# PEER gate one-hot build regrouped from four to eight tokens, with buffer tags shared anew and the first expert phase reordered

A Trainium2 kernel in Tile, reviewed for correctness before it was run.

## The reference

~~~python
import math
import jax, jax.numpy as jnp
from jax import lax
import numpy as np
D_MODEL = 1024
BATCH = 1
SEQ = 256
DEPTH = 2
D_MIX = D_MODEL
ATT_HEADS = 8
ATT_HD = 64
D_ATT = ATT_HEADS * ATT_HD
D_CONV = 256
CONV_GROUPS = 4
CONV_K = 31
D_RNN = 256
RNN_BLOCKS = 4
RNN_BD = D_RNN // RNN_BLOCKS
RNN_CONV_K = 4
RG_C = 8.0
Q_BLOCK = 128
EPS = 1e-6
Q0, Q1 = 0, D_ATT
K0, K1 = Q1, Q1 + D_ATT
V0, V1 = K1, K1 + D_ATT
F0, F1 = V1, V1 + ATT_HEADS
C0, C1 = F1, F1 + 2 * D_CONV
R0, R1 = C1, C1 + D_RNN
G0, G1 = R1, R1 + D_RNN
N_IN = G1
PEER_HEADS = 8
N_KEYS = 128
N_EXPERTS = N_KEYS * N_KEYS
D_KEY = 256
D_HALF = D_KEY // 2
TOPK = 16
TOK_CHUNK = 128
kernel_name = "hymba_fox_conformer_rglru_peer"
def rms_norm(x, g):
    xf = x.astype(jnp.float32)
    y = xf * lax.rsqrt(jnp.mean(xf * xf, axis=-1, keepdims=True) + EPS)
    return (y * g.astype(jnp.float32)).astype(x.dtype)
def layer_norm(x, g, b):
    xf = x.astype(jnp.float32)
    mu = jnp.mean(xf, axis=-1, keepdims=True)
    var = jnp.mean(jnp.square(xf - mu), axis=-1, keepdims=True)
    y = (xf - mu) * lax.rsqrt(var + EPS)
    return (y * g.astype(jnp.float32) + b.astype(jnp.float32)).astype(x.dtype)
def causal_dwconv(x, w, b):
    k = w.shape[0]
    y = lax.conv_general_dilated(
        x, w[:, None, :], window_strides=(1,), padding=[(k - 1, 0)],
        dimension_numbers=("NWC", "WIO", "NWC"), feature_group_count=x.shape[-1])
    return y + b
def forgetting_attention(q, k, v, log_f):
    b, s, h, hd = q.shape
    nb = s // Q_BLOCK
    scale = 1.0 / math.sqrt(hd)
    cum = jnp.cumsum(log_f.astype(jnp.float32), axis=1).transpose(0, 2, 1)
    q = q.transpose(0, 2, 1, 3)
    k = k.transpose(0, 2, 1, 3)
    v = v.transpose(0, 2, 1, 3)
    qb = q.reshape(b, h, nb, Q_BLOCK, hd).transpose(2, 0, 1, 3, 4)
    cb = cum.reshape(b, h, nb, Q_BLOCK).transpose(2, 0, 1, 3)
    kpos = jnp.arange(s)
    def one_block(args):
        qi, ci, blk = args
        qpos = blk * Q_BLOCK + jnp.arange(Q_BLOCK)
        logits = jnp.einsum("bhqd,bhkd->bhqk", qi, k).astype(jnp.float32) * scale
        logits = logits + ci[..., :, None] - cum[:, :, None, :]
        logits = jnp.where(kpos[None, :] <= qpos[:, None], logits, -jnp.inf)
        p = jax.nn.softmax(logits, axis=-1)
        return jnp.einsum("bhqk,bhkd->bhqd", p.astype(v.dtype), v)
    o = lax.map(one_block, (qb, cb, jnp.arange(nb)))
    return o.transpose(1, 0, 3, 2, 4).reshape(b, s, h * hd)
def conformer_conv(u, w_dw, b_dw, ln_g, ln_b):
    a, gate = u[..., :D_CONV], u[..., D_CONV:]
    y = a * jax.nn.sigmoid(gate)
    y = causal_dwconv(y, w_dw, b_dw)
    y = layer_norm(y, ln_g, ln_b)
    return jax.nn.silu(y)
def _lin_combine(c1, c2):
    a1, b1 = c1
    a2, b2 = c2
    return a1 * a2, a2 * b1 + b2
def rglru_block(xr, gate_in, conv_w, conv_b, w_r, b_r, w_i, b_i, lam):
    xr = causal_dwconv(xr, conv_w, conv_b)
    b, s, c = xr.shape
    xh = xr.reshape(b, s, RNN_BLOCKS, RNN_BD)
    r = jax.nn.sigmoid(jnp.einsum("bshi,hij->bshj", xh, w_r).reshape(b, s, c) + b_r)
    i = jax.nn.sigmoid(jnp.einsum("bshi,hij->bshj", xh, w_i).reshape(b, s, c) + b_i)
    log_a = -RG_C * r.astype(jnp.float32) * jax.nn.softplus(-lam.astype(jnp.float32))
    a = jnp.exp(log_a)
    mult = jnp.sqrt(-jnp.expm1(2.0 * log_a))
    bterm = mult * (i * xr).astype(jnp.float32)
    _, hs = lax.associative_scan(_lin_combine, (a, bterm), axis=1)
    return hs.astype(xr.dtype) * jax.nn.gelu(gate_in)
def peer(xn, wq, k1, k2, u_tab, v_tab):
    b, s, d = xn.shape
    t = b * s
    xt = xn.reshape(t, d)
    q = (xt @ wq).reshape(t, PEER_HEADS, D_KEY)
    q1, q2 = q[..., :D_HALF], q[..., D_HALF:]
    s1 = jnp.einsum("thd,hnd->thn", q1, k1).astype(jnp.float32)
    s2 = jnp.einsum("thd,hnd->thn", q2, k2).astype(jnp.float32)
    v1, i1 = lax.top_k(s1, TOPK)
    v2, i2 = lax.top_k(s2, TOPK)
    cand = (v1[..., :, None] + v2[..., None, :]).reshape(t, PEER_HEADS, TOPK * TOPK)
    sv, ci = lax.top_k(cand, TOPK)
    e1 = jnp.take_along_axis(i1, ci // TOPK, axis=-1)
    e2 = jnp.take_along_axis(i2, ci % TOPK, axis=-1)
    nc = t // TOK_CHUNK
    experts = (e1 * N_KEYS + e2).reshape(nc, TOK_CHUNK, PEER_HEADS * TOPK)
    gates = jax.nn.softmax(sv, axis=-1).astype(xn.dtype).reshape(nc, TOK_CHUNK, PEER_HEADS * TOPK)
    xc = xt.reshape(nc, TOK_CHUNK, d)
    def chunk(args):
        xi, ei, gi = args
        hid = jax.nn.gelu(jnp.einsum("td,tkd->tk", xi, u_tab[ei]))
        return jnp.einsum("tk,tkd->td", gi * hid, v_tab[ei])
    out = lax.map(chunk, (xc, experts, gates))
    return out.reshape(b, s, d)
def setup_inputs(seed: int = 0) -> dict:
    key = jax.random.key(seed)
    ks = jax.random.split(key, 26)
    L, D = DEPTH, D_MODEL
    nrm = jax.random.normal
    u_lr = jax.random.uniform(ks[14], (L, D_RNN), minval=0.9, maxval=0.999)
    p_lr = u_lr ** (1.0 / RG_C)
    lam = jnp.log(p_lr) - jnp.log1p(-p_lr)
    return {
        "x": nrm(ks[0], (BATCH, SEQ, D), jnp.float32),
        "norm1_g": 1.0 + 0.01 * nrm(ks[1], (L, D)),
        "w_in": nrm(ks[2], (L, D, N_IN)) * D ** -0.5,
        "b_forget": jax.random.uniform(ks[3], (L, ATT_HEADS), minval=1.0, maxval=5.0),
        "conv_dw_w": nrm(ks[4], (L, CONV_K, D_CONV)) * CONV_K ** -0.5,
        "conv_dw_b": 0.01 * nrm(ks[5], (L, D_CONV)),
        "conv_ln_g": 1.0 + 0.01 * nrm(ks[6], (L, D_CONV)),
        "conv_ln_b": 0.01 * nrm(ks[7], (L, D_CONV)),
        "rg_conv_w": nrm(ks[8], (L, RNN_CONV_K, D_RNN)) * RNN_CONV_K ** -0.5,
        "rg_conv_b": 0.01 * nrm(ks[9], (L, D_RNN)),
        "rg_w_r": nrm(ks[10], (L, RNN_BLOCKS, RNN_BD, RNN_BD)) * RNN_BD ** -0.5,
        "rg_b_r": 0.01 * nrm(ks[11], (L, D_RNN)),
        "rg_w_i": nrm(ks[12], (L, RNN_BLOCKS, RNN_BD, RNN_BD)) * RNN_BD ** -0.5,
        "rg_b_i": 0.01 * nrm(ks[13], (L, D_RNN)),
        "rg_lambda": lam,
        "w_out": nrm(ks[15], (L, D_MIX, D)) * D_MIX ** -0.5,
        "norm2_g": 1.0 + 0.01 * nrm(ks[16], (L, D)),
        "peer_wq": nrm(ks[17], (L, D, PEER_HEADS * D_KEY)) * D ** -0.5,
        "peer_k1": nrm(ks[18], (L, PEER_HEADS, N_KEYS, D_HALF)) * D_HALF ** -0.5,
        "peer_k2": nrm(ks[19], (L, PEER_HEADS, N_KEYS, D_HALF)) * D_HALF ** -0.5,
        "peer_u": nrm(ks[20], (L, N_EXPERTS, D)) * D ** -0.5,
        "peer_v": nrm(ks[21], (L, N_EXPERTS, D)) * 0.5 * PEER_HEADS ** -0.5,
        "final_g": 1.0 + 0.01 * nrm(ks[22], (D,)),
    }
def reference(x, norm1_g, w_in, b_forget, conv_dw_w, conv_dw_b, conv_ln_g, conv_ln_b,
              rg_conv_w, rg_conv_b, rg_w_r, rg_b_r, rg_w_i, rg_b_i, rg_lambda, w_out,
              norm2_g, peer_wq, peer_k1, peer_k2, peer_u, peer_v, final_g):
    b, s, _ = x.shape
    for l in range(DEPTH):
        h = rms_norm(x, norm1_g[l])
        proj = h @ w_in[l]
        q = proj[..., Q0:Q1].reshape(b, s, ATT_HEADS, ATT_HD)
        k = proj[..., K0:K1].reshape(b, s, ATT_HEADS, ATT_HD)
        v = proj[..., V0:V1].reshape(b, s, ATT_HEADS, ATT_HD)
        log_f = jax.nn.log_sigmoid((proj[..., F0:F1] + b_forget[l]).astype(jnp.float32))
        y_att = forgetting_attention(q, k, v, log_f)
        y_conv = conformer_conv(proj[..., C0:C1], conv_dw_w[l], conv_dw_b[l],
                                conv_ln_g[l], conv_ln_b[l])
        y_rnn = rglru_block(proj[..., R0:R1], proj[..., G0:G1], rg_conv_w[l], rg_conv_b[l],
                            rg_w_r[l], rg_b_r[l], rg_w_i[l], rg_b_i[l], rg_lambda[l])
        mixed = jnp.concatenate([y_att, y_conv.astype(x.dtype), y_rnn.astype(x.dtype)], axis=-1)
        x = x + mixed @ w_out[l]
        h2 = rms_norm(x, norm2_g[l])
        x = x + peer(h2, peer_wq[l], peer_k1[l], peer_k2[l], peer_u[l], peer_v[l])
    return rms_norm(x, final_g)
_drawn_inputs = setup_inputs
def setup_inputs(seed=0):
    import zlib
    import numpy as np
    out = dict(_drawn_inputs(seed))
    spreads = {}
    factors = {'norm1_g': 4.322,
     'conv_dw_b': 13.341,
     'conv_ln_g': 32.892,
     'conv_ln_b': 32.79,
     'rg_b_r': 25.73,
     'rg_b_i': 8.0,
     'norm2_g': 27.541,
     'final_g': 32.083,
     'rg_conv_b': 2.955}
    for name, (base, spread) in spreads.items():
        noise = np.random.default_rng([zlib.crc32(name.encode()), seed]).standard_normal(out[name].shape)
        drawn = base * np.exp(spread * noise) if base else spread * noise
        out[name] = __import__('jax').numpy.asarray(drawn.astype(out[name].dtype))
    for name, factor in factors.items():
        out[name] = (out[name] * factor).astype(out[name].dtype)
    return out
~~~

## The kernel before

This version passed the check below.

Parts that the change does not touch are left out, as marked.

~~~python
from contextlib import ExitStack
import concourse.bass as bass
import concourse.tile as tile
from concourse import mybir
from concourse._compat import with_exitstack
F32 = mybir.dt.float32
F32R = mybir.dt.float32r
BF16 = mybir.dt.bfloat16
F16 = mybir.dt.float16
U32 = mybir.dt.uint32
AF = mybir.ActivationFunctionType
ALU = mybir.AluOpType
AX = mybir.AxisListType
PSUM = bass.MemoryType.PSUM
P = 128
T = 256
D = 1024
KT = D // P
DEPTH = 2
EPS = 1e-6
NEG = -1.0e30
TINY = -3.0e38
GS = 2.0 ** 14
NV = 264
PG1, PG2, PCW, PCB, PLG, PLB, PRW, PRB, PBR, PBI, PLAM, PWR, PWI, PBF = (
    0, 8, 16, 78, 80, 82, 84, 92, 94, 96, 98, 100, 356, 612)
PW = 628
CID, CMASK, CTRI, CIO, CKS, CKB, CA, CB, CNH, CSM, CEP = (
    0, 128, 256, 512, 640, 648, 656, 657, 658, 659, 660)
CSEL = 661
TG = 32
TD = T - TG
NG = P // TG
CW = CSEL + TG
NX = P * P
TRUNK = ("R Q0 C1 C0 t7 t4 t8 c K0 t1 g L0 Q1 L1 K1 P0 Q2 L2 L3 t1 G t10 P1 t2 t6 W0 P2 K2 S P3 L4 L5 W1 Q3 "
         "t7 K3 P4 P5 W2 W3 t4 W4 L6 t12 L7 W5 t99 N P6 P7 W6 W7")
@with_exitstack
def hymba_peer_kernel(
    ctx: ExitStack,
    tc: tile.TileContext,
    x_in: bass.AP,
    cst_in: bass.AP,
    par_in: bass.AP,
    ws_in: bass.AP,
    wv_in: bass.AP,
    wo_in: bass.AP,
    wq_in: bass.AP,
    kt_in: bass.AP,
    u_in: bass.AP,
    v_in: bass.AP,
    ur_in: bass.AP,
    g1_in: bass.AP,
    g2_in: bass.AP,
    fg_in: bass.AP,
    out: bass.AP,
    depth=DEPTH,
    J1=36,
    ORDER=TRUNK,
    WORDER=(6, 7, 3, 0, 4, 1, 2, 5),
    TAIL=2,
    NRAW=3,
    NACT=3,
    NSPL=3,
    HG=4,
    QT=1,
    EARLY=1,
    QLEAD=2,
    WARM=12,
    NROW=3,
    GLEAD=4,
    GTAIL=12,
):
    nc = tc.nc
    V, S, G, TE = nc.vector, nc.scalar, nc.gpsimd, nc.tensor
    one = ctx.enter_context(tc.tile_pool(name="one", bufs=1))
    dr_p = ctx.enter_context(tc.tile_pool(name="dr", bufs=1, space=bass.MemoryType.DRAM))
    xd = [dr_p.tile([P, D], F32, name=f"xd{i}") for i in range(2)]
    raw_p = ctx.enter_context(tc.tile_pool(name="raw", bufs=NRAW))
    spl_p = ctx.enter_context(tc.tile_pool(name="spl", bufs=NSPL))
    psa = ctx.enter_context(tc.tile_pool(name="psa", bufs=4, space=PSUM))
    psb = ctx.enter_context(tc.tile_pool(name="psb", bufs=4, space=PSUM))
    sm_p = ctx.enter_context(tc.tile_pool(name="sm", bufs=2))
    def bank():
        return psa.tile([P, 512], F32, tag="a", name="bank")
    def bankb():
        return psb.tile([P, 512], F32, tag="b", name="bankb")
    cst = one.tile([P, CW], F32, name="cst")
    ident = cst[:, CID:CID + P]
    tri = cst[:, CTRI:CTRI + 2 * P]
    iota = cst[:, CIO:CIO + P]
    iota16 = cst[:, CIO:CIO + 16]
    XH = one.tile([P, KT, T], F32R, name="XH")
    XL = one.tile([P, KT, T], F32R, name="XL")
    ab = one.tile([P, P * TD], F32, name="ab")
    ab3 = ab.rearrange("p (n t) -> p n t", t=TD)
    SB = P * TD - 16384
    vr_in = v_in.rearrange("l a b d -> (l a b) d")
    iota_h = one.tile([P, P], F16, name="iota_h")
    iota_4 = one.tile([P, P, 4], F16, name="iota_4")
    iota_r = one.tile([P, 16, 16], F16, name="iota_r")
    identb = one.tile([P, P], BF16, name="identb")
    causalb = one.tile([P, P], BF16, name="causalb")
    def carve(off, *shape):
        n = 1
        for s in shape:
            n *= s
        a = ab[:, off:off + n]
        if len(shape) == 2:
            a = a.rearrange("p (a b) -> p a b", b=shape[1])
        elif len(shape) == 3:
            a = a.rearrange("p (a b c) -> p a b c", b=shape[1], c=shape[2])
        return a
    def load_gain(src, slot):
        gb = carve((2 + slot) * D, D)
        nc.sync.dma_start(out=gb, in_=src.unsqueeze(0).to_broadcast([P, D]))
        return gb
    x = [carve(i * D, D) for i in range(2)]
    nc.sync.dma_start(out=x[0], in_=x_in[0:P, :])
    gb = load_gain(g1_in[0], 0)
    nc.sync.dma_start(out=cst, in_=cst_in)
    nc.sync.dma_start(out=x[1], in_=x_in[P:T, :])
    def narrow_constants():
        V.tensor_copy(out=identb, in_=ident)
        V.tensor_copy(out=causalb, in_=cst[:, CMASK:CMASK + P])
        V.tensor_copy(out=iota_h, in_=iota)
        V.tensor_copy(out=iota_4, in_=iota.unsqueeze(2).to_broadcast([P, P, 4]))
        V.tensor_copy(out=iota_r, in_=iota16.unsqueeze(2).to_broadcast([P, 16, 16]))
    warm = carve(7 * D, 256).bitcast(BF16)
    V.memset(warm, 0.0)
    b = bankb()
    for _ in range(WARM):
        TE.matmul(out=b, lhsT=warm[:, 0:P], rhs=warm, start=True, stop=True)
    def load(src, w=D):
        with tc.high_priority(offset=0):
            r = raw_p.tile([P, w], F32, tag="raw", name="raw")
            nc.sync.dma_start(out=r, in_=src)
        return r
    last_lo = [None]
    def split(r, w=D, after=None):
        hi = spl_p.tile([P, w], F32R, tag="hi", name="hi")
        lo = spl_p.tile([P, w], F32R, tag="lo", name="lo")
        with ExitStack() as es:
            if after:
                for ins in after:
                    es.enter_context(tc.issue_after(ins.ins))
            else:
                es.enter_context(tc.high_priority(offset=0))
            S.activation(out=hi, in_=r, func=AF.Copy)
            last_lo[0] = V.tensor_tensor(out=lo, in0=r, in1=hi.bitcast(F32), op=ALU.subtract)
        return hi, lo
    def fixed_weight(src, ps, ready=None, n=T):
        hi, lo = ready or split(load(src))
        hi = hi.rearrange("p (k n) -> p k n", n=P)
        lo = lo.rearrange("p (k n) -> p k n", n=P)
# ... lines 156 to 160 left out
    def small(shape, tag, dt=F32):
        return sm_p.tile(shape, dt, tag=tag, name=tag)
# ... lines 163 to 168 left out
    def add_rows(tt, ps, gb):
        parts = []
        xg = carve((5 + tt) * D, D)
        for dh in range(2):
            xs = x[tt][:, dh * 512:(dh + 1) * 512]
            if ps is not None:
                V.tensor_tensor(out=xs, in0=xs, in1=ps[2 * tt + dh], op=ALU.add)
            a = small([P, 1], f"sq{dh}")
            S.activation(out=carve(7 * D + 512 * dh, 512), in_=xs, func=AF.Square,
                         scale=float(D) ** -0.5, accum_out=a)
            parts.append(a)
        def times_gain(dh):
            sl = slice(dh * 512, (dh + 1) * 512)
            V.tensor_tensor(out=xg[:, sl], in0=x[tt][:, sl], in1=gb[:, sl], op=ALU.mult)
        if ps is not None:
            times_gain(0)
        r, first = row_scale(tt, parts)
        if ps is None:
            times_gain(0)
        with tc.issue_after(first.ins):
            times_gain(1)
        return r, xg, first
# ... lines 191 to 195 left out
    def norm_heads(ps, gb):
        a = norm_head(0, ps, gb)
        if ps is None:
            with tc.issue_after(a[2].ins):
                b = norm_head(1, ps, gb)
        else:
            b = norm_head(1, ps, gb)
        return a[:2], b[:2]
    def norm_tail(tt, xg, dg):
        for kp in range(2):
# ... lines 206 to 210 left out
            h = XH[:, 4 * kp:4 * kp + 4, tt * P:(tt + 1) * P]
            bv = b.rearrange("p (k t) -> p k t", t=P)
            last = (S.activation(out=h, in_=bv, func=AF.Copy),
                    V.tensor_tensor(out=XL[:, 4 * kp:4 * kp + 4, tt * P:(tt + 1) * P], in0=bv,
                                    in1=h.bitcast(F32), op=ALU.subtract))
        return last
    def accumulate(pr, steps, tail):
        n = len(steps)
        def one_half(m, st, tt, dhs=(0, 1)):
            (ah, al), (hi, lo) = st
# ... lines 221 to 238 left out
    def accumulate_turned(ot, steps, tail, finish):
        n = len(steps)
        def block(m, st, d):
            chl, (hi, lo) = st
            w = slice(d * P, (d + 1) * P)
            TE.matmul(out=ot[d][:, 0:2 * TD], lhsT=hi[:, w],
                      rhs=chl.rearrange("p s t -> p (s t)"), start=(m == 0), stop=False)
            TE.matmul(out=ot[d][:, 0:TD], lhsT=lo[:, w], rhs=chl[:, 0, :], start=False,
                      stop=(m == n - 1))
        for m in range(n - tail):
# ... lines 249 to 256 left out
    def log1p_exp_neg_abs(dst, z, n, tag):
# ... lines 258 to 260 left out
        S.activation(out=e, in_=z, func=AF.Abs)
        S.activation(out=e, in_=e, func=AF.Tanh, scale=0.125)
        V.tensor_scalar(out=s, in0=e, scalar1=1.0, scalar2=None, op0=ALU.add)
        V.reciprocal(out=s, in_=s)
# ... lines 265 to 277 left out
    def trunk(l, mx_p, prev, gb):
        wv0 = load(wv_in[l, 0], 4 * NV)
        par = sm_p.tile([P, PW], F32, name="par", bufs=1)
        nc.sync.dma_start(out=par, in_=par_in[l])
        o = 8 * D
        MH = mx_p.tile([P, KT, T], F32R, name="MH")
        ML = mx_p.tile([P, KT, T], F32R, name="ML")
# ... lines 285 to 300 left out
        SL = carve(o, T); o += T
        PP = [carve(o + 384 * i, 384) for i in range(8)]; o += 8 * 384
        PTt = [carve(o + 384 * i, 384) for i in range(8)]; o += 8 * 384
        mean_c = carve(o, P); o += P
        def store_mixed(k, src):
            S.activation(out=MH[:, k, :], in_=src, func=AF.Copy)
            V.tensor_tensor(out=ML[:, k, :], in0=src, in1=MH[:, k, :].bitcast(F32),
                            op=ALU.subtract)
        def proj(i):
# ... lines 310 to 315 left out
        gb2 = load_gain(g2_in[l], 1)
        pv = [bankb() for _ in range(4)]
        wsp = []
        def value(i, tt):
# ... lines 320 to 331 left out
        def value_weights(i, after=None):
            wsp.append(split(load(wv_in[l, i], 4 * NV) if i else wv0, 4 * NV, after))
        if prev is not None:
            value_weights(0)
        head = norm_heads(prev, gb)
        for tt in range(2):
            done = norm_tail(tt, *head[tt])
            if prev is None and tt == 0:
                value_weights(0, done)
            value(0, tt)
            value_weights(1 + tt, done)
        if l == 0:
            with tc.issue_after(done[1].ins):
                narrow_constants()
        for i in range(1, 4):
# ... lines 347 to 350 left out
        for tt in range(2):
            S.activation(out=vsb[:, tt, 0:NV], in_=pv[2 * tt][:, 0:NV], func=AF.Copy)
            S.activation(out=vsb[:, tt, NV:512], in_=pv[2 * tt + 1][:, 0:512 - NV], func=AF.Copy)
        z = small([P, 34], "z")
        lf = small([P, 34], "lf")
# ... lines 356 to 372 left out
        def cums():
# ... lines 374 to 377 left out
            for h in range(0, 8, HG):
                S.activation(out=qT[64:80, h:h + HG, :],
                             in_=cumT.unsqueeze(1).to_broadcast([16, HG, T]), func=AF.Identity,
                             scale=cst[64:80, CA:CA + 1], bias=cst[64:80, CB:CB + 1])
                if h == 0:
                    S.activation(out=SL[64:80, :], in_=cumT, func=AF.Copy)
            for h in range(8):
                G.tensor_scalar(out=kT[64:80, h, :], in0=SL[64:80, :],
# ... lines 386 to 394 left out
        def conv_taps(n):
            for k, c in taps[:n]:
                w = par[:, PCW + c * 31 + k:PCW + c * 31 + k + 1]
                if k == 0:
                    S.activation(out=acc[:, c, :], in_=yp[:, c, 0:T], func=AF.Identity,
                                 scale=w, bias=par[:, PCB + c:PCB + c + 1])
                else:
                    V.scalar_tensor_tensor(out=acc[:, c, :], in0=yp[:, c, k:k + T], scalar=w,
                                           in1=acc[:, c, :], op0=ALU.mult, op1=ALU.add)
            del taps[:n]
        def layer_norm():
# ... lines 406 to 425 left out
            for c in range(2):
                V.tensor_tensor(out=acc[:, c, :], in0=acc[:, c, :], in1=y, op=ALU.mult)
                S.activation(out=acc2[:, c, :], in_=acc[:, c, :], func=AF.Silu,
                             scale=par[:, PLG + c:PLG + c + 1], bias=par[:, PLB + c:PLB + c + 1])
                store_mixed(4 + c, acc2[:, c, :])
        def rnn_in():
            for c in range(2):
                pr = proj(4 + c)
                S.activation(out=rp[:, c, 3:3 + T], in_=pr, func=AF.Copy)
                for k in range(4):
                    w = par[:, PRW + c * 4 + k:PRW + c * 4 + k + 1]
                    if k == 0:
                        S.activation(out=xr[:, c, :], in_=rp[:, c, 0:T], func=AF.Identity,
                                     scale=w, bias=par[:, PRB + c:PRB + c + 1])
                    else:
                        V.scalar_tensor_tensor(out=xr[:, c, :], in0=rp[:, c, k:k + T], scalar=w,
                                               in1=xr[:, c, :], op0=ALU.mult, op1=ALU.add)
# ... lines 443 to 457 left out
        def rnn_scan():
            decay()
            for c in range(2):
                S.activation(out=ga[:, c, :], in_=gr[:, c, :], func=AF.Exp,
                             scale=sp8n[:, c:c + 1])
                S.activation(out=gm[:, c, :], in_=gr[:, c, :], func=AF.Tanh,
                             scale=sp8[:, c:c + 1])
            V.tensor_tensor(out=gi, in0=gi, in1=xr, op=ALU.mult)
            S.activation(out=g2, in_=ga, func=AF.Square)
# ... lines 467 to 478 left out
        def query(hp):
            pq = proj(8 + 2 * hp)
            for e in range(2):
                S.activation(out=qT[0:64, 2 * hp + e, :], in_=pq[64 * e:64 * e + 64, :],
                             func=AF.Copy, scale=0.125)
        def key(hp):
            pk = proj(9 + 2 * hp)
            for e in range(2):
                S.activation(out=kT[0:64, 2 * hp + e, :], in_=pk[64 * e:64 * e + 64, :],
                             func=AF.Copy)
        def logits(h):
            b = bank()
# ... lines 491 to 504 left out
            for q, (c0, c1) in enumerate(((0, P), (P, 3 * P))):
                S.activation(out=pp[:, c0:c1], in_=pp[:, c0:c1], func=AF.Copy,
                             scale=sm[:, q:q + 1])
        def turn_probs(h):
            bt = bank()
            for q in range(3):
                TE.transpose(bt[:, q * P:(q + 1) * P], PP[h][:, q * P:(q + 1) * P], ident)
            S.activation(out=PTt[h], in_=bt[:, 0:3 * P], func=AF.Copy)
        pos = [None] * 4
        def weigh(h):
            hp, e = divmod(h, 2)
            r0 = 64 * e
            if e == 0:
                pos[hp] = bankb()
            po = pos[hp]
            pt = PTt[h]
# ... lines 521 to 526 left out
        step = {"C": conv_in, "t": conv_taps, "N": lambda _: layer_norm(),
                "c": lambda _: cums(), "R": lambda _: rnn_in(), "g": lambda _: rnn_gates(),
                "G": lambda _: rnn_out_gate(), "S": lambda _: rnn_scan(),
                "Q": query, "K": key, "L": logits, "P": turn_probs, "W": weigh}
        for s in ORDER.split():
            step[s[0]](int(s[1:] or 0))
        def out_step(k):
            return lambda: ((MH[:, k, :], ML[:, k, :]), split(load(wo_in[l, k])))
        pr = [bankb() for _ in range(4)]
        accumulate(pr, [out_step(k) for k in WORDER], TAIL)
        wq0 = split(load(wq_in[l, 0]))
        head = norm_heads(pr, gb2)
        done = [norm_tail(tt, *head[tt]) for tt in range(2)][1]
        wq = [wq0] + [split(load(wq_in[l, n]), D, done) for n in (1, 2)]
        for tt in range(2):
            nc.scalar.dma_start(out=xd[tt], in_=x[tt])
        return wq, head[1]
    def peer(l, oh_p, wq, rows, next_gain):
        o = SB
        sc = [carve(o + i * 2048, 16, P) for i in range(2)]; o += 4096
        qT = carve(o, 16, T)
        kT = carve(o + 4096, 16, P)
        cand = [carve(o + i * 512, 8, 64) for i in range(2)]; o += 4096
        tmp = [carve(o + i * 2048, 2048).bitcast(F16) for i in range(2)]; o += 4096
        rank = [[t[:, i * 2048:(i + 1) * 2048].rearrange("p (h a k) -> p h a k", h=8, k=16)
                 for t in tmp] for i in range(2)]
        work = carve(o, 8, P); o += 2048
        tv = carve(o, 2, 256); o += 512
        ti = carve(o, 2, 256).bitcast(U32); o += 512
        tf = carve(o, 2, 256); o += 512
        sv = carve(o, 2, P); o += 256
        ci = carve(o, 2, P).bitcast(U32); o += 256
        ea = carve(SB + 2048, 2, 3, P)
        ca_ = carve(SB + 3200, P).bitcast(U32)
        cb_ = carve(SB + 3328, P).bitcast(U32)
        cx = carve(SB + 3456, P)
        cif = carve(SB + 2944, 2, P)
        cih = carve(SB + 3584, P).bitcast(F16).rearrange("p (s k) -> p s k", k=P)
        nc.sync.dma_start(out=kT, in_=kt_in[l])
        eT = oh_p.tile([P, T], F32, name="eT", bufs=1)
        eH = oh_p.tile([P, 2, T], F16, name="eH", bufs=1)
        gT = oh_p.tile([P, 2, T], F32, name="gT", bufs=1)
        hG = oh_p.tile([P, D], F32, tag="hG", name="hG", bufs=1)
        idx = oh_p.tile([P, TG], U32, name="idx", bufs=1)
        gG = oh_p.tile([P, TG], F32, name="gG", bufs=1)
        cG = oh_p.tile([P, TG], F32, name="cG", bufs=1)
        aG = []
        def gathered_rows():
            xg, dg = rows
            dr = oh_p.tile([P, P], F32, tag="oa", name="dr")
            V.tensor_copy(out=dr.rearrange("p (g t) -> p g t", t=TG),
                          in_=dg[:, P - TG:P].unsqueeze(1).to_broadcast([P, NG, TG]))
            for dh in range(2):
                b = bank()
                TE.matmul(out=b, lhsT=dr, rhs=xg[:, dh * 512:(dh + 1) * 512],
                          start=True, stop=True)
                S.activation(out=hG[:, dh * 512:(dh + 1) * 512], in_=b, func=AF.Copy)
        def gathered_index():
            e = ea[:, 1, 0, :]
            V.scalar_tensor_tensor(out=e, in0=e, scalar=float(P), in1=ea[:, 1, 1, :],
                                   op0=ALU.mult, op1=ALU.add)
            b = bankb()
            for g in range(NG):
                for s in range(2):
                    TE.matmul(out=b[g * TG:(g + 1) * TG, s * TG:(s + 1) * TG],
                              lhsT=ident[:, P - TG:P],
                              rhs=ea[:, 1, 2 * s, g * TG:(g + 1) * TG], start=True, stop=True)
            V.tensor_scalar(out=idx, in0=b[:, 0:TG], scalar1=float(l * NX), scalar2=None,
                            op0=ALU.add)
            V.tensor_copy(out=gG, in_=b[:, TG:2 * TG])
        def fetch(src, i):
            r = oh_p.tile([P, D], F32, tag="row", name="row", bufs=NROW)
            G.indirect_dma_start(out=r, out_offset=None, in_=src,
                                 in_offset=bass.IndirectOffsetOnAxis(ap=idx[:, i:i + 1], axis=0))
            return r
        def gathered_dot(i):
            r = fetch(ur_in, i)
            with tc.issue_after(last_lo[0].ins):
                V.scalar_tensor_tensor(out=r, in0=r, scalar=1.0, in1=hG, op0=ALU.mult,
                                       op1=ALU.mult, accum_out=cG[:, i:i + 1])
        def gathered_gelu():
            S.activation(out=cG, in_=cG, func=AF.Gelu_apprx_tanh)
            V.tensor_tensor(out=cG, in0=cG, in1=gG, op=ALU.mult)
        def gathered_sum(i):
            r = fetch(vr_in, i)
            c = cG[:, i:i + 1]
            if i == 0:
                aG.append(oh_p.tile([P, D], F32, tag="hG", name="aG", bufs=1))
                with tc.issue_after(last_lo[0].ins):
                    V.tensor_scalar(out=aG[0], in0=r, scalar1=c, scalar2=None, op0=ALU.mult)
            else:
                with tc.issue_after(last_lo[0].ins):
                    V.scalar_tensor_tensor(out=aG[0], in0=r, scalar=c, in1=aG[0],
                                           op0=ALU.mult, op1=ALU.add)
        def top16(vals, idx, s, wk):
            V.max(vals[:, 0:8], s)
            V.max_index(idx[:, 0:8], vals[:, 0:8], s)
            V.match_replace(wk, vals[:, 0:8], s, TINY)
# ... lines 625 to 634 left out
        for n in range(16):
            b = bank()
            fixed_weight(wq_in[l, n], b[:, :T], wq[n] if n < 3 else None)
            if n % 4:
                emit_early(QT)
            if n == 4:
                gathered_rows()
            S.activation(out=qT[:, n, :], in_=b[:, :T], func=AF.Copy)
            if n % 4 == 3:
                for tt in range(2):
# ... lines 645 to 650 left out
                    S.activation(out=sc[tt][:, n - 3:n + 1, :].rearrange("p a b -> p (a b)"),
                                 in_=bs, func=AF.Copy)
                early.extend((tt, m) for tt in range(2) for m in range(n - 3, n + 1))
        tasks = []
        def second_prep(tt):
            V.tensor_copy(out=tf[:, tt, :], in_=ti[:, tt, :])
            vv = tv[:, tt, :].rearrange("p (h s k) -> p h s k", s=2, k=16)
            G.memset(cand[tt], TINY)
            for a, na, nb, p0, w in ((0, 1, 16, 0, 16), (1, 1, 8, 16, 8), (2, 1, 5, 24, 8),
                                     (3, 1, 4, 32, 8), (4, 1, 3, 40, 4), (5, 3, 2, 44, 4),
                                     (8, 8, 1, 56, 1)):
                dst = cand[tt][:, :, p0:p0 + na * w].rearrange("p h (a b) -> p h a b", b=w)
                V.tensor_tensor(
                    out=dst[:, :, :, 0:nb],
                    in0=vv[:, :, 0, a:a + na].unsqueeze(3).to_broadcast([P, 8, na, nb]),
                    in1=vv[:, :, 1, 0:nb].unsqueeze(2).to_broadcast([P, 8, na, nb]),
                    op=ALU.add)
        def second_level(tt, h):
# ... lines 669 to 691 left out
        def decode_index(tt, s):
            hit, idx = rank[s]
            tfv = tf[:, tt, :].rearrange("p (h s k) -> p h s k", s=2, k=16)
            S.activation(out=idx, in_=tfv[:, :, s, :].unsqueeze(3).to_broadcast([P, 8, 16, 16]),
                         func=AF.Copy)
            V.tensor_tensor(
                out=hit, in0=iota_r.unsqueeze(1).to_broadcast([P, 8, 16, 16]),
                in1=cih[:, s, :].rearrange("p (h k) -> p h k", k=16).unsqueeze(2)
                .to_broadcast([P, 8, 16, 16]), op=ALU.is_equal)
        def decode_sum(tt, s):
            hit, idx = rank[s]
            V.tensor_tensor(out=hit, in0=hit, in1=idx, op=ALU.mult)
            for n in (8, 4, 2):
                V.tensor_tensor(out=hit[:, :, 0:n, :], in0=hit[:, :, 0:n, :],
                                in1=hit[:, :, n:2 * n, :], op=ALU.add)
            V.tensor_tensor(
                out=ea[:, tt, s, :].rearrange("p (h k) -> p h k", k=16),
                in0=hit[:, :, 0, :], in1=hit[:, :, 1, :], op=ALU.add)
        def gates(tt):
            g = ea[:, tt, 2, :].rearrange("p (h k) -> p h k", k=16)
            svv = sv[:, tt, :].rearrange("p (h k) -> p h k", k=16)
            V.tensor_tensor(out=g, in0=svv, in1=svv[:, :, 0:1].to_broadcast([P, 8, 16]),
                            op=ALU.subtract)
            S.activation(out=g, in_=g, func=AF.Exp)
            gs = small([P, 8], "gs")
            V.tensor_reduce(out=gs, in_=g, axis=AX.X, op=ALU.add)
            V.reciprocal(out=gs, in_=gs)
            V.tensor_tensor(out=g, in0=g, in1=gs.unsqueeze(2).to_broadcast([P, 8, 16]),
                            op=ALU.mult)
        def turn(tt):
            b = bankb()
            for s in range(3):
                TE.transpose(b[:, s * P:(s + 1) * P], ea[:, tt, s, :], ident)
            sl = slice(tt * P, (tt + 1) * P)
            S.activation(out=eH[:, :, sl], in_=b[:, 0:2 * P].rearrange("p (s t) -> p s t", t=P),
                         func=AF.Copy)
            S.activation(out=eT[:, sl], in_=b[:, P:2 * P], func=AF.Copy)
            g = b[:, 2 * P:3 * P]
            gh = sm_p.tile([P, P], F16, name="gh", bufs=1)
            V.tensor_scalar(out=gh, in0=g, scalar1=GS, scalar2=None, op0=ALU.mult)
            V.tensor_copy(out=gT[:, 0, sl], in_=gh)
            V.scalar_tensor_tensor(out=gh, in0=g, scalar=GS, in1=gT[:, 0, sl],
                                   op0=ALU.mult, op1=ALU.subtract)
            V.tensor_copy(out=gT[:, 1, sl], in_=gh)
        for tt in (1, 0):
            for t, n in early:
                if t == tt:
                    tasks.append((1.0, lambda tt=tt, n=n: first_level(tt, n)))
            tasks.append((1.4, lambda tt=tt: second_prep(tt)))
            for h in range(8):
                tasks.append((0.8, lambda tt=tt, h=h: second_level(tt, h)))
            tasks.append((1.7, lambda tt=tt: decode_ranks(tt)))
            for s in range(2):
                tasks.append((1.2, lambda tt=tt, s=s: decode_index(tt, s)))
                tasks.append((2.3, lambda tt=tt, s=s: decode_sum(tt, s)))
            tasks.append((0.8, lambda tt=tt: gates(tt)))
            tasks.append((1.0, lambda tt=tt: turn(tt)))
            if tt == 1:
                tasks.append((0.8, gathered_index))
        jc = [0]
        tq = [0]
        def quad():
            q = tq[0]
            t0 = 4 * q
            oa = oh_p.tile([P, P, 4], F16, tag="oa", name="oa")
            ob = oh_p.tile([P, 2, 4, P], F16, tag="ob", name="ob")
            V.tensor_tensor(out=oa, in0=iota_4,
                            in1=eH[:, 0, t0:t0 + 4].unsqueeze(1).to_broadcast([P, P, 4]),
                            op=ALU.is_equal)
            if NACT:
                na = NACT + NACT % 2
                oe = oh_p.tile([P, P, na], F16, tag="oe", name="oe")
                V.tensor_tensor(out=oe, in0=iota_4[:, :, 0:na],
                                in1=eH[:, 1, t0:t0 + na].unsqueeze(1).to_broadcast([P, P, na]),
                                op=ALU.is_equal)
            for i in range(4):
                t = t0 + i
                for s in range(2):
                    if i < NACT:
                        S.activation(out=ob[:, s, i, :], in_=oe[:, :, i], func=AF.Copy,
                                     scale=gT[:, s, t:t + 1])
                    else:
                        V.tensor_scalar(out=ob[:, s, i, :], in0=iota_h, scalar1=eT[:, t:t + 1],
                                        scalar2=gT[:, s, t:t + 1],
                                        op0=ALU.is_equal, op1=ALU.mult)
            b = bankb()
            for i in range(4):
                for s in range(2):
                    TE.matmul(out=b[:, i * P:(i + 1) * P], lhsT=oa[:, :, i], rhs=ob[:, s, i, :],
                              start=(s == 0), stop=(s == 1))
            bv = b.rearrange("p (t n) -> p n t", n=P)
            j = jc[0]
            if j > 0:
                a = ab3[:, 0:j, t0:t0 + 4]
                V.tensor_tensor(out=a, in0=a, in1=bv[:, 0:j, :], op=ALU.mult)
            if j < P:
                S.activation(out=ab3[:, j:P, t0:t0 + 4], in_=bv[:, j:P, :], func=AF.Copy)
            tq[0] += 1
        def hpair():
            j = jc[0]
            b = bank()
            fixed_weight(u_in[l, j], b[:, 0:TD], n=TD)
            fixed_weight(u_in[l, j + 1], b[:, TD:2 * TD], n=TD)
            bv = b[:, 0:2 * TD].rearrange("p (n t) -> p n t", t=TD)
            n = 4 * tq[0]
            if n == 0:
                S.activation(out=ab3[:, j:j + 2, :], in_=bv, func=AF.Gelu_apprx_tanh)
            else:
                hg = oh_p.tile([P, 2, TD], F32, tag="hg", name="hg")
                S.activation(out=hg[:, :, 0:n], in_=bv[:, :, 0:n], func=AF.Gelu_apprx_tanh)
                a = ab3[:, j:j + 2, 0:n]
                V.tensor_tensor(out=a, in0=a, in1=hg[:, :, 0:n], op=ALU.mult)
                if n < TD:
                    S.activation(out=ab3[:, j:j + 2, n:TD], in_=bv[:, :, n:TD],
                                 func=AF.Gelu_apprx_tanh)
            jc[0] += 2
        total = sum(w for w, _ in tasks)
        done = 0.0
        ti_ = 0
        for jp in range(J1 // 2):
            want = total * (jp + 1) / (J1 // 2)
            while ti_ < len(tasks) and done + tasks[ti_][0] * 0.5 <= want:
                tasks[ti_][1]()
                done += tasks[ti_][0]
                ti_ += 1
            hpair()
        while ti_ < len(tasks):
            tasks[ti_][1]()
            ti_ += 1
        def out_step(j):
            def f():
                chl = oh_p.tile([P, 2, TD], F32R, tag="hg", name="chl")
                w = split(load(v_in[l, :, j, :]))
                c = ab3[:, j, :]
                S.activation(out=chl[:, 0, :], in_=c, func=AF.Copy, scale=1.0 / GS)
                V.scalar_tensor_tensor(out=chl[:, 1, :], in0=c, scalar=1.0 / GS,
                                       in1=chl[:, 0, :].bitcast(F32),
                                       op0=ALU.mult, op1=ALU.subtract)
                return chl, w
            return f
        rest = (P - J1) // 2
        begun = []
        dots = 0
        for jp in range(rest):
            while tq[0] < TD // 4 and tq[0] < (jp + 1) * (TD // 4) / (rest - QLEAD):
                quad()
            if jp >= rest - EARLY:
                begun.append(out_step(len(begun))())
            hpair()
            while dots < TG and dots < (jp + 1) * TG / (rest - GLEAD):
                gathered_dot(dots)
                dots += 1
        gathered_gelu()
        ot = [bankb() for _ in range(4)] + [bank() for _ in range(4)]
        steps = [lambda b=b: b for b in begun] + [out_step(j) for j in range(len(begun), P)]
        gains = []
        def with_sum(i, f):
            def g():
                st = f()
                gathered_sum(i)
                return st
            return g
        for i in range(TG):
            j = 4 + i * (P - GTAIL) // TG
            steps[j] = with_sum(i, steps[j])
        def with_reload(f):
            def g():
                for tt in range(2):
                    nc.scalar.dma_start(out=x[tt], in_=xd[tt])
                gains.append(load_gain(next_gain, 0))
                return f()
            return g
        steps[P // 2] = with_reload(steps[P // 2])
        oT = carve(3 * D, KT, TD)
        y = []
        def finish(d):
            tb = carve(9 * D + (d % 2) * TD, TD)
            S.activation(out=tb, in_=ot[d][:, TD:2 * TD], func=AF.Copy)
            V.tensor_tensor(out=oT[:, d, :], in0=ot[d][:, 0:TD], in1=tb, op=ALU.add)
            dh, q = divmod(d, 4)
            if q == 0:
                y.append([bankb(), bankb()] if dh == 0 else [bankb(), bankb()])
                TE.matmul(out=y[dh][1][P - TG:P, :], lhsT=cst[:, CSEL:CSEL + TG],
                          rhs=aG[0][:, dh * 512:(dh + 1) * 512], start=True, stop=True)
            TE.transpose(y[dh][0][:, q * P:(q + 1) * P], oT[:, d, 0:P], ident)
            TE.transpose(y[dh][1][0:P - TG, q * P:(q + 1) * P], oT[:, d, P:TD], ident)
        accumulate_turned(ot, steps, TAIL, finish)
        return [y[0][0], y[1][0], y[0][1], y[1][1]], gains[0]
    prev = None
    for l in range(depth):
        with tc.tile_pool(name=f"mx{l}", bufs=1, reuse_waits="tile") as mx_p:
            wq, rows_g = trunk(l, mx_p, prev, gb)
        with tc.tile_pool(name=f"oh{l}", bufs=2, reuse_waits="tile") as oh_p:
            prev, gb = peer(l, oh_p, wq, rows_g, g1_in[l + 1] if l + 1 < depth else fg_in)
    rows = [add_rows(tt, prev, gb) for tt in range(2)]
    for tt, (r, xg, _) in enumerate(rows):
        for dh in range(2):
            xs = xg[:, dh * 512:(dh + 1) * 512]
            if dh:
                V.tensor_scalar(out=xs, in0=xs, scalar1=r, scalar2=None, op0=ALU.mult)
            else:
                S.activation(out=xs, in_=xs, func=AF.Copy, scale=r)
            nc.sync.dma_start(out=out[tt * P:(tt + 1) * P, dh * 512:(dh + 1) * 512], in_=xs)
def layout(inputs):
# ... lines 896 to 898 left out
    L = DEPTH
# ... lines 900 to 968 left out
def kernel(**inputs):
# ... lines 970 to 974 left out
    for name, a in arrays.items():
        feed[f"in_{name}_dram"] = a
        args.append(nc.dram_tensor(f"in_{name}_dram", a.shape, mybir.dt.from_np(a.dtype),
                                   kind="ExternalInput").ap())
    args.append(nc.dram_tensor("out_0_dram", (T, D), F32, kind="ExternalOutput").ap())
    with tile.TileContext(nc) as tc:
        hymba_peer_kernel(tc, *args)
    r = _run(nc, [feed], core_ids=[0])
    return r.results[0]["out_0_dram"].reshape(1, T, D)
~~~

## The change

The change builds the gate matrix for eight tokens at a time. One Vector compare now makes both one-hot factors. Four tokens are scaled on ScalarE and four by one Vector multiply against float16 gates kept in `gTh`. Most of the room for the larger tiles comes from keeping one row buffer for the U gather, with V-gather rows placed in the `oab` slots; half of the `chl` tiles are placed in the `ob` slots. The routing tasks of the first expert phase are queued behind each pair's weight split so that the expert matmuls are fed first, and `J1` rises to 40.

~~~diff
--- before.py
+++ after.py
@@ -54,21 +54,21 @@
     g2_in: bass.AP,
     fg_in: bass.AP,
     out: bass.AP,
     depth=DEPTH,
-    J1=36,
+    J1=40,
     ORDER=TRUNK,
     WORDER=(6, 7, 3, 0, 4, 1, 2, 5),
     TAIL=2,
     NRAW=3,
-    NACT=3,
     NSPL=3,
     HG=4,
     QT=1,
     EARLY=1,
     QLEAD=2,
     WARM=12,
-    NROW=3,
+    NROW=1,
+    NCH=2,
     GLEAD=4,
     GTAIL=12,
 ):
     nc = tc.nc
@@ -95,10 +95,9 @@
     ab = one.tile([P, P * TD], F32, name="ab")
     ab3 = ab.rearrange("p (n t) -> p n t", t=TD)
     SB = P * TD - 16384
     vr_in = v_in.rearrange("l a b d -> (l a b) d")
-    iota_h = one.tile([P, P], F16, name="iota_h")
-    iota_4 = one.tile([P, P, 4], F16, name="iota_4")
+    iota_8 = one.tile([P, P, 8], F16, name="iota_8")
     iota_r = one.tile([P, 16, 16], F16, name="iota_r")
     identb = one.tile([P, P], BF16, name="identb")
     causalb = one.tile([P, P], BF16, name="causalb")
     def carve(off, *shape):
@@ -122,10 +121,9 @@
     nc.sync.dma_start(out=x[1], in_=x_in[P:T, :])
     def narrow_constants():
         V.tensor_copy(out=identb, in_=ident)
         V.tensor_copy(out=causalb, in_=cst[:, CMASK:CMASK + P])
-        V.tensor_copy(out=iota_h, in_=iota)
-        V.tensor_copy(out=iota_4, in_=iota.unsqueeze(2).to_broadcast([P, P, 4]))
+        V.tensor_copy(out=iota_8, in_=iota.unsqueeze(2).to_broadcast([P, P, 8]))
         V.tensor_copy(out=iota_r, in_=iota16.unsqueeze(2).to_broadcast([P, 16, 16]))
     warm = carve(7 * D, 256).bitcast(BF16)
     V.memset(warm, 0.0)
     b = bankb()
@@ -562,19 +560,19 @@
         cx = carve(SB + 3456, P)
         cif = carve(SB + 2944, 2, P)
         cih = carve(SB + 3584, P).bitcast(F16).rearrange("p (s k) -> p s k", k=P)
         nc.sync.dma_start(out=kT, in_=kt_in[l])
-        eT = oh_p.tile([P, T], F32, name="eT", bufs=1)
+        gTh = oh_p.tile([P, 2, T], F16, name="gTh", bufs=1)
         eH = oh_p.tile([P, 2, T], F16, name="eH", bufs=1)
-        gT = oh_p.tile([P, 2, T], F32, name="gT", bufs=1)
+        gT = oh_p.tile([P, 2, T // 8, 4], F32, name="gT", bufs=1)
         hG = oh_p.tile([P, D], F32, tag="hG", name="hG", bufs=1)
         idx = oh_p.tile([P, TG], U32, name="idx", bufs=1)
         gG = oh_p.tile([P, TG], F32, name="gG", bufs=1)
         cG = oh_p.tile([P, TG], F32, name="cG", bufs=1)
         aG = []
         def gathered_rows():
             xg, dg = rows
-            dr = oh_p.tile([P, P], F32, tag="oa", name="dr")
+            dr = oh_p.tile([P, P], F32, tag="oab", name="dr")
             V.tensor_copy(out=dr.rearrange("p (g t) -> p g t", t=TG),
                           in_=dg[:, P - TG:P].unsqueeze(1).to_broadcast([P, NG, TG]))
             for dh in range(2):
                 b = bank()
@@ -594,9 +592,12 @@
             V.tensor_scalar(out=idx, in0=b[:, 0:TG], scalar1=float(l * NX), scalar2=None,
                             op0=ALU.add)
             V.tensor_copy(out=gG, in_=b[:, TG:2 * TG])
         def fetch(src, i):
-            r = oh_p.tile([P, D], F32, tag="row", name="row", bufs=NROW)
+            if src is ur_in:
+                r = oh_p.tile([P, D], F32, tag="row", name="row", bufs=NROW)
+            else:
+                r = oh_p.tile([P, D], F32, tag="oab", name="row")
             G.indirect_dma_start(out=r, out_offset=None, in_=src,
                                  in_offset=bass.IndirectOffsetOnAxis(ap=idx[:, i:i + 1], axis=0))
             return r
         def gathered_dot(i):
@@ -724,16 +725,14 @@
                 TE.transpose(b[:, s * P:(s + 1) * P], ea[:, tt, s, :], ident)
             sl = slice(tt * P, (tt + 1) * P)
             S.activation(out=eH[:, :, sl], in_=b[:, 0:2 * P].rearrange("p (s t) -> p s t", t=P),
                          func=AF.Copy)
-            S.activation(out=eT[:, sl], in_=b[:, P:2 * P], func=AF.Copy)
             g = b[:, 2 * P:3 * P]
-            gh = sm_p.tile([P, P], F16, name="gh", bufs=1)
-            V.tensor_scalar(out=gh, in0=g, scalar1=GS, scalar2=None, op0=ALU.mult)
-            V.tensor_copy(out=gT[:, 0, sl], in_=gh)
-            V.scalar_tensor_tensor(out=gh, in0=g, scalar=GS, in1=gT[:, 0, sl],
+            V.tensor_scalar(out=gTh[:, 0, sl], in0=g, scalar1=GS, scalar2=None, op0=ALU.mult)
+            V.scalar_tensor_tensor(out=gTh[:, 1, sl], in0=g, scalar=GS, in1=gTh[:, 0, sl],
                                    op0=ALU.mult, op1=ALU.subtract)
-            V.tensor_copy(out=gT[:, 1, sl], in_=gh)
+            V.tensor_copy(out=gT[:, :, 16 * tt:16 * tt + 16, :],
+                          in_=gTh[:, :, sl].rearrange("p s (o e) -> p s o e", e=8)[:, :, :, 0:4])
         for tt in (1, 0):
             for t, n in early:
                 if t == tt:
                     tasks.append((1.0, lambda tt=tt, n=n: first_level(tt, n)))
@@ -749,56 +748,53 @@
             if tt == 1:
                 tasks.append((0.8, gathered_index))
         jc = [0]
         tq = [0]
-        def quad():
-            q = tq[0]
-            t0 = 4 * q
-            oa = oh_p.tile([P, P, 4], F16, tag="oa", name="oa")
-            ob = oh_p.tile([P, 2, 4, P], F16, tag="ob", name="ob")
-            V.tensor_tensor(out=oa, in0=iota_4,
-                            in1=eH[:, 0, t0:t0 + 4].unsqueeze(1).to_broadcast([P, P, 4]),
+        def octet():
+            t0 = 8 * tq[0]
+            oab = oh_p.tile([P, 2, P, 8], F16, tag="oab", name="oab")
+            ob = oh_p.tile([P, 2, 2, 4, P], F16, tag="ob", name="ob")
+            V.tensor_tensor(out=oab, in0=iota_8.unsqueeze(1).to_broadcast([P, 2, P, 8]),
+                            in1=eH[:, :, t0:t0 + 8].unsqueeze(2).to_broadcast([P, 2, P, 8]),
                             op=ALU.is_equal)
-            if NACT:
-                na = NACT + NACT % 2
-                oe = oh_p.tile([P, P, na], F16, tag="oe", name="oe")
-                V.tensor_tensor(out=oe, in0=iota_4[:, :, 0:na],
-                                in1=eH[:, 1, t0:t0 + na].unsqueeze(1).to_broadcast([P, P, na]),
-                                op=ALU.is_equal)
-            for i in range(4):
-                t = t0 + i
-                for s in range(2):
-                    if i < NACT:
-                        S.activation(out=ob[:, s, i, :], in_=oe[:, :, i], func=AF.Copy,
-                                     scale=gT[:, s, t:t + 1])
-                    else:
-                        V.tensor_scalar(out=ob[:, s, i, :], in0=iota_h, scalar1=eT[:, t:t + 1],
-                                        scalar2=gT[:, s, t:t + 1],
-                                        op0=ALU.is_equal, op1=ALU.mult)
-            b = bankb()
+            oS = ob[:, 0, :, :, :]
+            oV = ob[:, 1, :, :, :].rearrange("p s a b -> p s (a b)").rearrange(
+                "p s (n t) -> p s n t", t=4)
             for i in range(4):
                 for s in range(2):
-                    TE.matmul(out=b[:, i * P:(i + 1) * P], lhsT=oa[:, :, i], rhs=ob[:, s, i, :],
-                              start=(s == 0), stop=(s == 1))
-            bv = b.rearrange("p (t n) -> p n t", n=P)
+                    S.activation(out=oS[:, s, i, :], in_=oab[:, 1, :, i], func=AF.Copy,
+                                 scale=gT[:, s, tq[0], i:i + 1])
+            V.tensor_tensor(out=oV,
+                            in0=oab[:, 1, :, 4:8].unsqueeze(1).to_broadcast([P, 2, P, 4]),
+                            in1=gTh[:, :, t0 + 4:t0 + 8].unsqueeze(2).to_broadcast([P, 2, P, 4]),
+                            op=ALU.mult)
             j = jc[0]
-            if j > 0:
-                a = ab3[:, 0:j, t0:t0 + 4]
-                V.tensor_tensor(out=a, in0=a, in1=bv[:, 0:j, :], op=ALU.mult)
-            if j < P:
-                S.activation(out=ab3[:, j:P, t0:t0 + 4], in_=bv[:, j:P, :], func=AF.Copy)
+            for q in range(2):
+                b = bankb()
+                for i in range(4):
+                    for s in range(2):
+                        TE.matmul(out=b[:, i * P:(i + 1) * P], lhsT=oab[:, 0, :, 4 * q + i],
+                                  rhs=oV[:, s, :, i] if q else oS[:, s, i, :],
+                                  start=(s == 0), stop=(s == 1))
+                bv = b.rearrange("p (t n) -> p n t", n=P)
+                tq0 = t0 + 4 * q
+                if j > 0:
+                    a = ab3[:, 0:j, tq0:tq0 + 4]
+                    V.tensor_tensor(out=a, in0=a, in1=bv[:, 0:j, :], op=ALU.mult)
+                if j < P:
+                    S.activation(out=ab3[:, j:P, tq0:tq0 + 4], in_=bv[:, j:P, :], func=AF.Copy)
             tq[0] += 1
         def hpair():
             j = jc[0]
             b = bank()
             fixed_weight(u_in[l, j], b[:, 0:TD], n=TD)
             fixed_weight(u_in[l, j + 1], b[:, TD:2 * TD], n=TD)
             bv = b[:, 0:2 * TD].rearrange("p (n t) -> p n t", t=TD)
-            n = 4 * tq[0]
+            n = 8 * tq[0]
             if n == 0:
                 S.activation(out=ab3[:, j:j + 2, :], in_=bv, func=AF.Gelu_apprx_tanh)
             else:
-                hg = oh_p.tile([P, 2, TD], F32, tag="hg", name="hg")
+                hg = oh_p.tile([P, 2, TD], F32, tag="hg", name="hg", bufs=NCH)
                 S.activation(out=hg[:, :, 0:n], in_=bv[:, :, 0:n], func=AF.Gelu_apprx_tanh)
                 a = ab3[:, j:j + 2, 0:n]
                 V.tensor_tensor(out=a, in0=a, in1=hg[:, :, 0:n], op=ALU.mult)
                 if n < TD:
@@ -809,33 +805,37 @@
         done = 0.0
         ti_ = 0
         for jp in range(J1 // 2):
             want = total * (jp + 1) / (J1 // 2)
-            while ti_ < len(tasks) and done + tasks[ti_][0] * 0.5 <= want:
-                tasks[ti_][1]()
-                done += tasks[ti_][0]
-                ti_ += 1
             hpair()
+            with tc.issue_after(last_lo[0].ins):
+                while ti_ < len(tasks) and done + tasks[ti_][0] * 0.5 <= want:
+                    tasks[ti_][1]()
+                    done += tasks[ti_][0]
+                    ti_ += 1
         while ti_ < len(tasks):
             tasks[ti_][1]()
             ti_ += 1
         def out_step(j):
             def f():
-                chl = oh_p.tile([P, 2, TD], F32R, tag="hg", name="chl")
-                w = split(load(v_in[l, :, j, :]))
+                if j % 4 < 2:
+                    chl = oh_p.tile([P, 2, TD], F32R, tag="hg", name="chl", bufs=NCH)
+                else:
+                    chl = oh_p.tile([P, 2, TD], F32R, tag="ob", name="chl")
                 c = ab3[:, j, :]
                 S.activation(out=chl[:, 0, :], in_=c, func=AF.Copy, scale=1.0 / GS)
                 V.scalar_tensor_tensor(out=chl[:, 1, :], in0=c, scalar=1.0 / GS,
                                        in1=chl[:, 0, :].bitcast(F32),
                                        op0=ALU.mult, op1=ALU.subtract)
+                w = split(load(v_in[l, :, j, :]))
                 return chl, w
             return f
         rest = (P - J1) // 2
         begun = []
         dots = 0
         for jp in range(rest):
-            while tq[0] < TD // 4 and tq[0] < (jp + 1) * (TD // 4) / (rest - QLEAD):
-                quad()
+            while tq[0] < TD // 8 and tq[0] < (jp + 1) * (TD // 8) / (rest - QLEAD):
+                octet()
             if jp >= rest - EARLY:
                 begun.append(out_step(len(begun))())
             hpair()
             while dots < TG and dots < (jp + 1) * TG / (rest - GLEAD):
~~~

## The check

The check is the build for the chip, then a run in the instruction-level simulator with its race detector on. The run must end, and the outputs must be finite and agree with the reference within bounds. The ways it can end:

A. it passes
B. a data race: two accesses to the same memory (SBUF, PSUM or DRAM) that nothing orders, a PSUM bank conflict among them
C. a semaphore race: a wait that different increments can meet, or an increment or clear that is not ordered with a wait and can change what the wait sees
D. deadlock or hang: instructions wait on each other for ever, whether the build finds the cycle, the simulator stops, or the run times out
E. NaN or inf turns up in an output or on the way
F. wrong values: finite, but they differ from the reference by more than the check allows
G. a read of memory that was never written or still holds another tile's data, or an access out of bounds
H. the build refuses the kernel: no space, an operand or instruction that the hardware rules do not allow, or a check of the builder such as low-precision accumulation
I. the chip stops the program with an error

## The review, before the run

**Space.** Bytes per partition in the `oh` pool:
- Removed: `eT` 1024, `oa` 2×1024, `oe` 2×1024, two of the three `row` slots 8192, and half of `gT` 1024.
- Added: `gTh` 1024, `oab` 2×4096, and `ob` grows from 2×2048 to 2×4096.
- The pool goes from about 32640 to 31616. `iota_8` costs 768 more than the two tiles it replaces, and `gh` gives back 256.
- The peer phase therefore shrinks by 512. The trunk phase grows by 512, but `MH` and `ML` take only 16 KiB of `mx_p`; the elided trunk lines could hold more.

**Indices.**
- `gT` is `[P, 2, 32, 4]`. `turn` fills groups `16*tt:16*tt+16` with elements 0–3 of each eight tokens. The read `gT[:, s, tq[0], i:i+1]` is token `8*tq+i`, which matches.
- The Vector half multiplies `oab[:, 1, :, 4:8]` by `gTh[:, :, t0+4:t0+8]`. The matmuls with `q=1` use `oab[:, 0, :, 4+i]` and `oV[:, s, :, i]`, the same token. `oS` and `oV` are disjoint halves of `ob`, both fully written.
- TD/8 is 28 exactly. With `rest`=44 and `QLEAD`=2, all octets exist at jp=41, before the early `out_step` at jp=43. Dots finish at jp=38.
- `n = 8 * tq[0]` agrees with the tokens the octets have written.

**Operand shapes.** The compare and the multiply need at most three free dimensions, for example strides 256, 0, 1. `decode_index` already issues that form. `scalar_tensor_tensor` now mixes float32 PSUM with float16 SBUF input; no visible line did this before, but the engine converts each stream to fp32.

**Numerics.** Gates times 2^14 fit float16. The residual uses the same rounded high part as before, and a one-hot times a float16 value is exact.

**PSUM.** Each octet takes two `bankb` tiles out of four. The four groups in a bank run one after another, and each is closed before the next start. By the Trainium skill's PSUM page, a start clears bits and not data, so finished columns survive. Tile orders the ScalarE and Vector reads of one bank.

**Slots.**
- `oab`: `dr` is freed by its two matmuls, then come 28 octets, then 32 V rows. Each row is freed by its accumulate into `aG`, so a fetch waits only on older work.
- `row` with one slot serialises the U gather; the next fetch waits for the previous dot and nothing later.
- `hg`: the early `chl` (j=0) holds one slot and the last `hpair` uses the other.
- `ob`: columns with j%4 ≥ 2. The two tail steps, 126 and 127, both use `ob`, which has two slots. For its `chl` slot step 4 needs only step 0 finished, so progress follows step order.

**Ordering.** `with tc.issue_after(last_lo[0].ins)` adds only same-engine edges from tasks to an earlier subtraction. That `lo` depends on a load, on `hi` and on slots freed by earlier expert matmuls, never on the tasks behind it. No cycle appears.

**Shared arena.** With `J1`=40 the first phase writes `ab` up to element 8960. The routing scratch starts at `SB`=12288. The range past 8192 held trunk data, which is dead by then and tracked within the one tile `ab`. `gathered_rows` reads `xg` at 6144–7168 before the first `hpair`. The full-column octet copies come after the remaining tasks are drained.

**Names.** `iota_h`, `iota_4`, `eT` and `NACT` have no remaining use in the visible code. `src is ur_in` compares the same parameter object. Tags shared across dtypes and sizes existed before.

**Least trusted.** The slot sharing of `oab` and `ob` across the octet-to-output transition, together with the tight SBUF budget, deserves the least trust. The counts close in both.

Chances: A 83%, B 2%, C 1%, D 4%, E 1%, F 3%, G 2%, H 4%, I 0%.

Forecast: A

## The result

The version passed the check. It also gave the right result on a Trainium2 chip.

## Which parts matter

Each of these was run through the same check:

- the change without its part at lines 796 to 818 (from `n = 4 * tq[0]`) of the kernel before: gave wrong values ("output 0 (1, 256, 1024): relative error 3.784e-01 (under 2e-2 is asked for); farthest at (0, 102, 369): 58.36442184448242 for -41.11022186279297")

## Why

The one partial run decides one place. It restores lines 796 to 818 of the kernel before and keeps the rest. Three edits go back together: `n = 8 * tq[0]`, `bufs=NCH`, and the order of `hpair()` and the tasks.

**Token count.** `octet()` adds one to `tq[0]` for eight tokens and copies gates into columns `j:P`. `hpair()` must multiply in those tokens and write Gelu plainly only in the rest. With `n = 4 * tq[0]`, tokens `4*tq` to `8*tq-1` are counted as not yet built. The write to `ab3[:, j:j + 2, n:TD]` then replaces their gates by bare Gelu. The later `scale=1.0 / GS` makes those terms almost vanish.

Token 102 is built when `tq` becomes 13 and stays in the bad range through `tq` = 25. At 28 octets over 42 trips this is jp 18 to 36, or 38 of 128 columns. The run gave finite wrong values: "relative error 3.784e-01 (under 2e-2 is asked for)", farthest at token 102. The other two reverted edits do not explain it. `NCH` is 2, which is also the pool's `bufs=2`, and the old task order passed in the kernel before.

**Gate halves.** ScalarE reads `gT[:, s, tq[0], i:i+1]`. `turn` filled it through `"p s (o e) -> p s o e", e=8` cut at `0:4`, so the entry is token `8*tq+i`. The Vector half reads `gTh[:, :, t0 + 4:t0 + 8]` with `oab[:, 1, :, 4:8]`. The matmul takes `4 * q + i` of `oab[:, 0]` and `i` of `oV` or `oS`. An offset of four in the token index of `gT`, `gTh` or `oab` alone would mix the factors of two tokens (not run). A gate is at most 1, so gate times 2^14 fits float16.

**`hg` slots.** In code order the end of the loop writes: `chl` of column 0, then `hg` of the last `hpair`. There are two slots, so both fit. With `EARLY=2`, `chl` of columns 0 and 1 would stand before the last `hg`. That `hg` would wait for `chl` 0, whose matmuls into `ot` need four `bank()` slots. The last `hpair` still holds one until its `hg` is written, so this would close a cycle (not run).

**`ob` and `oab` slots.** Columns with `j % 4 >= 2` use `ob`, so the two tail columns 126 and 127 fit its two slots. Each V row takes one `oab` slot and is released by its accumulate into `aG`. Tile's slot reuse orders the first two V gathers behind the readers of the last two octets' `oab` tiles.

**Task order.** `with tc.issue_after(last_lo[0].ins)` ties only the Vector instructions of the tasks, and only to a subtraction emitted earlier. That subtraction needs no result of those tasks.

**Arena and space.** `J1=40` fills `ab` to element 40 × 224 = 8960, below the scratch at `SB` = 12288. A `J1` of 56 would reach 12544, over the first 256 elements of `sc[0]` in that scratch; whether a task would still read them by then depends partly on lines left out (not run). The `oh` pool shrinks from 32640 to 31616 bytes per partition.

**Not settled.** No run leaves out the other parts singly, so slot sharing and the task order rest on counts and the whole pass. The passing version's error is not shown, nor its speed. The accumulation helpers are partly left out.

## On a chip

The version gave the right result on a Trainium2 chip, so for that run nothing is left open on values. The PSUM page of the Trainium skill says that the written-bits persist from earlier kernels; the gate matmuls begin each group with `start=(s == 0)`, so they do not depend on that state. Nothing shown settles the speed, or other inputs.

## The review in hindsight

The forecast was right. The step that the partial run bears out is "`n = 8 * tq[0]` agrees with the tokens the octets have written": with the old factor, and two edits beside it undone, the kernel gave wrong values. The review gave this only one sentence and put least trust in slot sharing and the SBUF budget. It did not say what a mismatch would do, namely that `hpair` would write bare Gelu over gates already copied into the column. The slot counts for `hg`, `ob` and `oab` match the pass, but no run tests them singly. Its pool totals of 32640 and 31616 bytes follow from the printed shapes.

## What to carry to other kernels

When a loop's unit of work changes, find every place where its counter is turned into an extent, in other functions too. Here `tq[0]` counts octets, and one reader left at four tokens per count gave finite wrong values without any build error or race. Where two producers share a buffer and the second chooses between multiply and overwrite by such an extent, check both sides with the number of a token outside the first unit.
